# A change to a kernel

A Trainium2 kernel in raw Bass. Each change is traced through the code before it is run; then its result is given, and at the end why.

## The inputs

From the reference program:

~~~python
D_MODEL = 1024
BATCH = 1
SEQ = 4096
DEPTH = 2
N_A_LAYERS = DEPTH // 2
N_B_LAYERS = DEPTH - N_A_LAYERS
POOL_WINDOWS = (2, 4, 8, 16)
N_POOL_GROUPS = len(POOL_WINDOWS)
POOL_GROUP = D_MODEL // N_POOL_GROUPS
MAX_POOL = max(POOL_WINDOWS)
HEAD_DIM = 64
N_Q_HEADS = D_MODEL // HEAD_DIM
N_KV_HEADS = 4
Q_PER_KV = N_Q_HEADS // N_KV_HEADS
WINDOW = 128
BLOCK = 128
ROPE_THETA = 10000.0
N_GROUPS = 4
EXPERTS_PER_GROUP = 8
N_EXPERTS = N_GROUPS * EXPERTS_PER_GROUP
TOP_K_IN_GROUP = 2
D_EXPERT = 512
PLE_DIM = 256
EPS = 1e-6
kernel_name = 'yoco_pool_swa_sink_hier_moe_ple'
_drawn_inputs = setup_inputs
def setup_inputs(seed: int = 0) -> dict:
    key = jax.random.key(seed)
    ks = jax.random.split(key, 32)
    f32 = jnp.float32
    def nrm(k, shape, scale):
        return jax.random.normal(k, shape, f32) * scale
    D = D_MODEL
    QD = N_Q_HEADS * HEAD_DIM
    KD = N_KV_HEADS * HEAD_DIM
    positions = (jnp.arange(SEQ, dtype=jnp.int32)[None, :]
                 + jax.random.randint(ks[2], (BATCH, 1), 0, 1024, dtype=jnp.int32))
    return {
        'x': nrm(ks[0], (BATCH, SEQ, D), 1.0),
        'p': nrm(ks[1], (DEPTH, BATCH, SEQ, PLE_DIM), 1.0),
        'positions': positions,
        'g_mix': 1.0 + nrm(ks[3], (DEPTH, D), 0.05),
        'g_ffn': 1.0 + nrm(ks[4], (DEPTH, D), 0.05),
        'pool_w': nrm(ks[5], (N_A_LAYERS, N_POOL_GROUPS, POOL_GROUP, POOL_GROUP), POOL_GROUP ** -0.5),
        'pool_scale': 1.0 + nrm(ks[6], (N_A_LAYERS, D), 0.1),
        'g_kv': 1.0 + nrm(ks[7], (D,), 0.05),
        'w_k': nrm(ks[8], (D, KD), D ** -0.5),
        'w_v': nrm(ks[9], (D, KD), D ** -0.5),
        'w_q': nrm(ks[10], (N_B_LAYERS, D, QD), D ** -0.5),
        'w_o': nrm(ks[11], (N_B_LAYERS, QD, D), QD ** -0.5),
        'sinks': nrm(ks[12], (N_B_LAYERS, N_Q_HEADS), 0.5),
        'w_group_router': nrm(ks[13], (DEPTH, D, N_GROUPS), D ** -0.5),
        'b_group_router': nrm(ks[14], (DEPTH, N_GROUPS), 0.01),
        'w_expert_router': nrm(ks[15], (DEPTH, D, N_EXPERTS), D ** -0.5),
        'b_expert_router': nrm(ks[16], (DEPTH, N_EXPERTS), 0.01),
        'w_exp_gate': nrm(ks[17], (DEPTH, N_EXPERTS, D, D_EXPERT), D ** -0.5),
        'w_exp_up': nrm(ks[18], (DEPTH, N_EXPERTS, D, D_EXPERT), D ** -0.5),
        'w_exp_down': nrm(ks[19], (DEPTH, N_EXPERTS, D_EXPERT, D), D_EXPERT ** -0.5),
        'g_ple': 1.0 + nrm(ks[20], (DEPTH, D), 0.05),
        'w_ple_gate': nrm(ks[21], (DEPTH, D, D), D ** -0.5),
        'w_ple_up': nrm(ks[22], (DEPTH, PLE_DIM, D), 0.5 * PLE_DIM ** -0.5),
        'g_final': 1.0 + nrm(ks[23], (D,), 0.05),
    }
def setup_inputs(seed=0):
    import zlib
    import numpy as np
    out = dict(_drawn_inputs(seed))
    spreads = {}
    factors = {'g_kv': 4.008,
     'sinks': 24.594,
     'b_group_router': 3.15,
     'b_expert_router': 2.951,
     'g_ple': 5.188}
    for name, (base, spread) in spreads.items():
        noise = np.random.default_rng([zlib.crc32(name.encode()), seed]).standard_normal(out[name].shape)
        drawn = base * np.exp(spread * noise) if base else spread * noise
        out[name] = __import__('jax').numpy.asarray(drawn.astype(out[name].dtype))
    for name, factor in factors.items():
        out[name] = (out[name] * factor).astype(out[name].dtype)
    return out
~~~

## The kernel

This version passes the check below. Parts that the changes do not touch are left out, as marked.

~~~python
from contextlib import ExitStack
import numpy as np
import concourse.bass as bass
from concourse import mybir
F32 = mybir.dt.float32
BF16 = mybir.dt.bfloat16
I32 = mybir.dt.int32
U32 = mybir.dt.uint32
ALU = mybir.AluOpType
ACT = mybir.ActivationFunctionType
AX_X = mybir.AxisListType.X
P = 128
D = 1024
T = 4096
NT = T // P
KD = D // P
WINDOWS = (2, 4, 8, 16)
POOL_GROUP = D // len(WINDOWS)
TAIL = max(WINDOWS)
HEAD = 64
NQ = 16
NKV = 4
KVW = NKV * HEAD
NGRP = 4
EPG = 8
NE = NGRP * EPG
NLOG = NGRP + NE
F = 512
KF = F // P
PLE = 256
KPLE = PLE // P
EPS = 1e-6
NEG = -1.0e30
# ... lines 34 to 40 stand in the diff
        return
    eng.wait_ge(sem, value)
class Mem:
    def __init__(self, nc, tag, stack):
        self.nc, self.tag, self.stack = nc, tag, stack
        stack.enter_context(nc.cleanup_on_exit())
    def sb(self, name, shape, dt=F32):
        return self.stack.enter_context(self.nc.sbuf_tensor(f"{self.tag}_{name}", shape, dt))
    def ps(self, name, shape, dt=F32):
        return self.stack.enter_context(self.nc.psum_tensor(f"{self.tag}_ps_{name}", shape, dt))
    def sem(self, name):
        return self.nc.alloc_semaphore(f"{self.tag}_{name}")
    def sems(self, names):
        return [self.sem(n) for n in names.split()]
def row(vec):
    n = vec.shape[0]
    return vec.rearrange("(o n) -> o n", o=1).to_broadcast([P, n])
def mm3(pe, out, lhs_hi, lhs_lo, rhs_hi, rhs_lo, first, last):
    pe.matmul(out, lhs_hi, rhs_hi, start=first, stop=False)
    pe.matmul(out, lhs_hi, rhs_lo, start=False, stop=False)
    return pe.matmul(out, lhs_lo, rhs_hi, start=False, stop=last)
def constants_phase(nc, C):
    with ExitStack() as stack:
        m = Mem(nc, "cst", stack)
        keep = m.sb("keep", [P, 4, P])
        count = m.sb("count", [P, P])
        inv_count = m.sb("inv_count", [P, 4, P])
        filled, masked, band_ready = m.sems("filled masked band_ready")
        block = stack.enter_context(nc.Block())
        @block.gpsimd
        def _(pool):
            pool.memset(C.ident[:], 0.0).then_inc(filled, 1)
# ... lines 73 to 109 left out
        def _(dve):
            dve.wait_ge(masked, 17)
            dve.tensor_copy(C.ident_bf[:], C.ident[:]).then_inc(band_ready, 1)
# ... lines 113 to 117 left out
            dve.tensor_tensor(inv_count[:], inv_count[:], keep[:], ALU.mult).then_inc(band_ready, 1)
            dve.wait_ge(band_ready, 7)
            for g, w in enumerate(WINDOWS):
                dve.scalar_tensor_tensor(out=C.band[:, g, :], in0=keep[:, g, :], scalar=1.0 / w, in1=C.ident[:],
                                         op0=ALU.mult, op1=ALU.subtract).then_inc(band_ready, 1)
                dve.tensor_tensor(C.band_first[:, g, :], inv_count[:, g, :], C.ident[:],
                                  ALU.subtract).then_inc(band_ready, 1)
def load_router(nc, sp, A, m_wr, m_bias, layer, loaded):
    with nc.allow_non_contiguous_dma(reason="router columns, once"):
        sp.dma_start(m_wr[:, :, 0:NGRP],
                     A["w_group_router"][layer].rearrange("(k p) n -> p k n", p=P)).then_inc(loaded, 16)
        sp.dma_start(m_wr[:, :, NGRP:NLOG],
                     A["w_expert_router"][layer].rearrange("(k p) n -> p k n", p=P)).then_inc(loaded, 16)
        sp.dma_start(m_bias[:, 0:NGRP], row(A["b_group_router"][layer])).then_inc(loaded, 16)
        sp.dma_start(m_bias[:, NGRP:NLOG], row(A["b_expert_router"][layer])).then_inc(loaded, 16)
def pool_phase(nc, A, C):
    with ExitStack() as stack:
# ... lines 135 to 152 left out
        ps_pool = m.ps("pool", [P, KD, P])
        ps_mix = m.ps("mix", [P, D])
        ps_T = m.ps("T", [P, KD, P])
        ps_log = m.ps("log", [P, 512])
        loaded, folded, w_ready = m.sems("loaded folded w_ready")
        x_loaded, h1_stored, row_stored = ([m.sem(f"{n}{u}") for u in (0, 1)] for n in ("x_ld", "h1_st", "row_st"))
        ssx_done, msx_done, rsx_done, xn_done, pool_done, pooled_done, mix_done, h1_done = m.sems(
            "ssx_done msx_done rsx_done xn_done pool_done pooled_done mix_done h1_done")
        ssh_done, msh_done, rsh_done, hn_done, hi_done, lo_done, T_done, hnT_done, log_done, logits_done = m.sems(
            "ssh_done msh_done rsh_done hn_done hi_done lo_done T_done hnT_done log_done logits_done")
# ... lines 163 to 167 left out
        zeros_done, spare_filled = m.sems("zeros_done spare_filled")
        block = stack.enter_context(nc.Block())
        def steps(eng, step):
            step(0, 0, True, False)
            step(1, 1, True, True)
            with eng.Fori(1, NT // 2) as i:
# ... lines 174 to 177 left out
        def _(sp):
# ... lines 179 to 185 left out
            def step(t, u, mixer, router, more=True):
# ... lines 187 to 190 left out
                if router:
                    sp.wait_ge(lo_done, t)
                    sp.dma_start(row_t[t - 1], hrow[v][:]).then_inc(row_stored[v], 16)
                if mixer:
                    sp.wait_ge(h1_done, t + 1)
                    sp.dma_start(h1_t[t], h1[u][:]).then_inc(h1_stored[u], 16)
                    sp.dma_start(spare_t[t + (MAX_TILES + 1 - NT)], zeros[:]).then_inc(spare_filled, 16)
# ... lines 198 to 200 left out
            with sp.Fori(1, NT // 2 - 1) as i:
# ... lines 202 to 223 left out
        def _(act):
            def step(t, u, mixer, router):
# ... lines 226 to 229 left out
                if mixer:
# ... lines 231 to 235 left out
                    act.activation(xn[u][:], x[u][:], ACT.Copy, scale=rsx[:, u:u + 1]).then_inc(xn_done, 1)
                if router:
                    act.wait_ge(hn_done, t)
                    wait(act, row_stored[v], done(t - 3, v) if not isinstance(t, int) or t >= 3 else 0)
                    act.activation(hrow[v][:, 0:D], hn[v][:], ACT.Copy).then_inc(hi_done, 1)
                if mixer:
                    act.wait_ge(pool_done, t + 1)
                    wait(act, mix_done, t)
                    act.activation(pooled[:], ps_pool[:], ACT.Copy).then_inc(pooled_done, 1)
            steps(act, step)
        @block.vector
        def _(dve):
            dve.wait_ge(loaded, 16 * 8)
            for k in range(KD):
                g = k * P // POOL_GROUP
                dve.scalar_tensor_tensor(out=wpool[:, k, :], in0=wpool[:, k, :], scalar=g_mix[:, k:k + 1],
                                         in1=scale_row[:, g * POOL_GROUP:(g + 1) * POOL_GROUP],
                                         op0=ALU.mult, op1=ALU.mult).then_inc(w_ready, 1)
            def step(t, u, mixer, router):
                v = 1 - u
                if router:
                    dve.wait_ge(ssh_done, t)
                    dve.tensor_scalar(msh[:, v:v + 1], ssh[:, v:v + 1], 1.0 / D, EPS, ALU.mult, ALU.add).then_inc(msh_done, 1)
                if mixer:
                    dve.wait_ge(ssx_done, t + 1)
                    dve.tensor_scalar(msx[:, u:u + 1], ssx[:, u:u + 1], 1.0 / D, EPS, ALU.mult, ALU.add).then_inc(msx_done, 1)
                if router:
                    dve.wait_ge(rsh_done, t)
                    wait(dve, T_done, t - 2)
                    dve.scalar_tensor_tensor(out=hn[v][:], in0=h1[v][:], scalar=rsh[:, v:v + 1], in1=g_ffn[:],
                                             op0=ALU.mult, op1=ALU.mult).then_inc(hn_done, 1)
                    dve.wait_ge(hi_done, t)
                    dve.wait_ge(hn_done, t)
                    dve.tensor_tensor(hrow[v][:, D:2 * D], hn[v][:], hrow[v][:, 0:D], ALU.subtract).then_inc(lo_done, 1)
# ... lines 270 to 272 left out
                if mixer:
                    dve.wait_ge(mix_done, t + 1)
                    wait(dve, h1_stored[u], done(t - 2, u) if not isinstance(t, int) or t >= 2 else 0)
                    dve.tensor_tensor(h1[u][:], ps_mix[:], x[u][:], ALU.add).then_inc(h1_done, 1)
                if router:
                    dve.wait_ge(log_done, t)
                    dve.tensor_tensor(C.logits[:, bass.ds(t - 1, 1), :].rearrange("p a b -> p (a b)"), ps_log[:, 0:NLOG], bias[:],
# ... lines 280 to 282 left out
        def _(pe):
            pe.wait_ge(w_ready, KD)
            def step(t, u, mixer, router):
                v = 1 - u
                if mixer:
                    pe.wait_ge(xn_done, t + 1)
                    wait(pe, pooled_done, t)
                    first = isinstance(t, int) and t == 0
# ... lines 291 to 320 left out
def route_phase(nc, C, layer):
    with ExitStack() as stack:
        m = Mem(nc, f"rt{layer}", stack)
# ... lines 324 to 330 left out
        el = m.sb("el", [P, NT, NE])
# ... lines 332 to 336 left out
        one_hot = [m.sb(f"one_hot{c}", [P, NT, NE]) for c in (0, 1)]
        both = m.sb("both", [P, NT, NE])
        total = m.sb("total", [P, NT, NE])
        scan = [m.sb(f"scan{c}", [P, NT, NE]) for c in (0, 1)]
        tiles_i = m.sb("tiles_i", [P, NE], I32)
        tiles_f = [m.sb(f"tiles_f{c}", [P, NE]) for c in (0, 1, 2)]
        ends_f = m.sb("ends_f", [P, NE + 1])
# ... lines 344 to 351 left out
        is_hi = [m.sb(f"is_hi{c}", [P, B, MAX_TILES], BF16) for c in (0, 1)]
        token = [m.sb(f"token{c}", [P, B, 2, MAX_TILES], BF16) for c in (0, 1)]
        part = m.sb("part", [P, 2, MAX_TILES])
        ps_before = m.ps("before", [P, NT, NE])
        ps_total = m.ps("total", [P, NT, NE])
        ps_token = m.ps("token", [P, 512])
        s, e_in, e_out, ranked, summed, hot_done, token_done = m.sems(
            "dve_step exp_in exp_out ranked summed hot_done token_done")
# ... lines 360 to 367 left out
        def _(pe):
            pe.wait_ge(ranked, 1)
            for h in (0, 1):
                tt = slice(h * NT // 2, (h + 1) * NT // 2)
# ... lines 372 to 374 left out
            for b in range(2 * NT // B):
                pe.wait_ge(hot_done, b + 1)
                for j in range(B):
                    mm = pe.matmul(ps_token[:, 0:2 * MAX_TILES], is_lo[b % 2][:, j, :],
                                   token[b % 2][:, j, :, :].rearrange("p a b -> p (a b)"),
                                   start=b == 0 and j == 0, stop=b == 2 * NT // B - 1 and j == B - 1)
                mm.then_inc(token_done, 1)
        @block.vector
        def _(dve):
# ... lines 384 to 397 left out
            dve.tensor_tensor(ex[:], gl[:, :, 0:NGRP], gmax[:, :, 0:1].to_broadcast([P, NT, NGRP]),
                              ALU.subtract).then_inc(e_in, 1)
# ... lines 400 to 402 left out
            link(dve.tensor_scalar(pen[:], pen[:], -NEG, NEG, ALU.mult, ALU.add))
# ... lines 404 to 412 left out
            dve.tensor_tensor(ediff[:], emax[:, :, 1], emax[:, :, 0], ALU.subtract).then_inc(e_in, 1)
            for c in (0, 1):
                link(dve.tensor_copy(esel[:, c, :], eidx[:, :, c]))
                link(dve.tensor_tensor(one_hot[c][:], C.iota[:, 0:NE].unsqueeze(1).to_broadcast([P, NT, NE]),
                                       esel[:, c, :].unsqueeze(2).to_broadcast([P, NT, NE]), ALU.is_equal))
# ... lines 418 to 422 left out
            link(dve.tensor_tensor(den[:], den[:], esum[:], ALU.mult))
            link(dve.reciprocal(C.gates[:, 0, :], den[:]))
            link(dve.tensor_tensor(C.gates[:, 1, :], C.gates[:, 0, :], ediff[:], ALU.mult))
# ... lines 426 to 442 left out
            while step < NE:
                dve.tensor_copy(tiles_f[1 - b][:, 0:step], tiles_f[b][:, 0:step])
                link(dve.tensor_tensor(tiles_f[1 - b][:, step:NE], tiles_f[b][:, step:NE], tiles_f[b][:, 0:NE - step], ALU.add))
                b, step = 1 - b, 2 * step
            link(dve.memset(ends_f[:, 0:1], 0.0))
            link(dve.tensor_copy(ends_f[:, 1:NE + 1], tiles_f[b][:]))
            link(dve.tensor_copy(C.ends[:], ends_f[0:1, :]))
            link(dve.tensor_tensor(scan[a][:], scan[a][:], total[:], ALU.subtract))
            link(dve.tensor_tensor(scan[a][:], scan[a][:], ps_before[:], ALU.add))
            link(dve.scalar_tensor_tensor(out=scan[a][:], in0=ends_f[:, 0:NE].unsqueeze(1).to_broadcast([P, NT, NE]),
                                          scalar=float(P), in1=scan[a][:], op0=ALU.mult, op1=ALU.add))
            for c in (0, 1):
                link(dve.tensor_tensor(scan[1 - a][:], scan[a][:], one_hot[c][:], ALU.mult))
                link(dve.reduce_sum(slot_f[:, c, :], scan[1 - a][:], axis=AX_X))
            link(dve.tensor_copy(slot_i[:], slot_f[:]))
            link(dve.tensor_scalar(slot_f[:], slot_f[:], float(P), None, ALU.add))
            link(dve.tensor_copy(C.slot_row[:], slot_f[:]))
            flat = slot_i[:].rearrange("p c t -> p (c t)")
            link(dve.tensor_scalar(lo_i[:], flat, P - 1, None, ALU.bitwise_and))
            link(dve.tensor_scalar(hi_i[:], flat, 7, None, ALU.arith_shift_right))
            link(dve.tensor_copy(lo_f[:], lo_i[:]))
            link(dve.tensor_copy(hi_f[:], hi_i[:]))
            for b8 in range(2 * NT // B):
                w = b8 % 2
                cols = slice(b8 * B, (b8 + 1) * B)
                wait(dve, token_done, b8 - 1)
                t0 = b8 * B % NT
                dve.tensor_tensor(is_lo[w][:], C.iota[:].unsqueeze(1).to_broadcast([P, B, P]),
                                  lo_f[:, cols].unsqueeze(2).to_broadcast([P, B, P]), ALU.is_equal)
                link(dve.tensor_tensor(is_hi[w][:], C.iota[:, 0:MAX_TILES].unsqueeze(1).to_broadcast([P, B, MAX_TILES]),
                                       hi_f[:, cols].unsqueeze(2).to_broadcast([P, B, MAX_TILES]), ALU.is_equal))
                dve.tensor_scalar(token[w][:, :, 0, :], is_hi[w][:], C.lane[:, 0:1], None, ALU.mult)
                link(dve.tensor_tensor(token[w][:, :, 1, :], is_hi[w][:],
                                       C.iota[:, t0:t0 + B].unsqueeze(2).to_broadcast([P, B, MAX_TILES]), ALU.mult))
                dve.sem_inc(hot_done, 1)
            dve.wait_ge(token_done, 2 * NT // B)
            link(dve.tensor_copy(part[:].rearrange("p a b -> p (a b)"), ps_token[:, 0:2 * MAX_TILES]))
            link(dve.scalar_tensor_tensor(out=part[:, 0, :], in0=part[:, 1, :], scalar=float(P), in1=part[:, 0, :],
                                          op0=ALU.mult, op1=ALU.add))
            link(dve.tensor_copy(C.slot_token[:], part[:, 0, :]))
# ... lines 483 to 489 stand in the diff
        xrow = m.sb("xrow", [P, 2 * D], BF16)
        xT = m.sb("xT", [P, 2, KD, P], BF16)
        silu = m.sb("silu", [P, F])
        a32 = m.sb("a32", [P, F])
        a = m.sb("a", [P, 2, F], BF16)
# ... lines 495 to 509 stand in the diff
        block = stack.enter_context(nc.Block())
# ... lines 511 to 542 stand in the diff
                with act.Fori(first, end) as k:
                    act.wait_ge(gate_mm, k + 1)
                    act.activation(silu[:], ps_gate[:], ACT.Silu).then_inc(silu_done, 1)
                    store(k - 1, y_stored)
# ... lines 547 to 567 stand in the diff
                pool.sem_inc(token_seen, 1)
                pool.indirect_dma_start(xrow[:], None, C.hn_rows, bass.IndirectOffsetOnAxis(ap=token[:, 0:1], axis=0)).then_inc(gathered, 16)
            def tiles(e):
                first, end = bounds(pool, e)
                with pool.Fori(first, end) as k:
                    pool.wait_ge(xT_mm, k + 1)
                    gather(k + 1)
# ... lines 575 to 611 stand in the diff
                pe.wait_ge(gathered, 16 * k + 16)
                for h in (0, 1):
# ... lines 614 to 645 stand in the diff
def split_weights(nc, C, tag, gains, jobs):
    depth = 4
    with ExitStack() as stack:
        m = Mem(nc, tag, stack)
        width = max(job[2].shape[1] for job in jobs)
        raw = [m.sb(f"raw{i}", [P, width]) for i in range(depth)]
        raw_loaded = [m.sem(f"raw_loaded{i}") for i in range(depth)]
        gain_loaded, gain_done, hi_done, lo_done = m.sems("gain_loaded gain_done hi_done lo_done")
        block = stack.enter_context(nc.Block())
        @block.sync
        def _(sp):
            with nc.allow_non_contiguous_dma(reason="one gain per partition, once"):
                for vec, _, gain in gains:
                    sp.dma_start(gain, vec.rearrange("(k p) -> p k", p=P)).then_inc(gain_loaded, 16)
            for n, (sources, _, hi, _) in enumerate(jobs):
                wait(sp, lo_done, n - depth + 1)
                for parts, rows in sources:
                    sp.dma_start(raw[n % depth][parts, 0:hi.shape[1]], rows).then_inc(raw_loaded[n % depth], 16)
        loads = [0] * depth
        landed = []
        for n, (sources, _, _, _) in enumerate(jobs):
            loads[n % depth] += 16 * len(sources)
            landed.append(loads[n % depth])
        @block.scalar
        def _(act):
            wait(act, gain_done, len(gains))
            for n, (_, gain, hi, _) in enumerate(jobs):
                act.wait_ge(raw_loaded[n % depth], landed[n])
                act.activation(hi, raw[n % depth][:, 0:hi.shape[1]], ACT.Copy,
                               scale=1.0 if gain is None else gain).then_inc(hi_done, 1)
        @block.vector
        def _(dve):
            wait(dve, gain_loaded, 16 * len(gains))
            for _, factor, gain in gains:
                dve.tensor_scalar(gain, gain, factor, None, ALU.mult).then_inc(gain_done, 1)
            wait(dve, gain_done, len(gains))
            for n, (_, gain, hi, lo) in enumerate(jobs):
                dve.wait_ge(hi_done, n + 1)
                src = raw[n % depth][:, 0:hi.shape[1]]
                dve.scalar_tensor_tensor(out=lo, in0=src, scalar=1.0 if gain is None else gain, in1=hi,
                                         op0=ALU.mult, op1=ALU.subtract).then_inc(lo_done, 1)
def rotary_tables(nc, A, C, cos, sin):
# ... lines 688 to 696 left out
    with ExitStack() as stack:
# ... lines 698 to 702 left out
        loaded, step_done, ready = m.sems("loaded step_done ready")
# ... lines 704 to 714 left out
        def _(dve):
# ... lines 716 to 724 left out
            shape = [P, NT, nf]
            link(dve.tensor_tensor(sin[:], pos[:].unsqueeze(2).to_broadcast(shape), inv[:].unsqueeze(1).to_broadcast(shape), ALU.mult))
            link(dve.tensor_scalar(turns[:], sin[:], 1.0 / two_pi, magic, ALU.mult, ALU.add))
            link(dve.tensor_scalar(turns[:], turns[:], -magic, None, ALU.add))
            for c in (c1, c2, c3):
                link(dve.scalar_tensor_tensor(out=sin[:], in0=turns[:], scalar=-c, in1=sin[:], op0=ALU.mult, op1=ALU.add))
            link(dve.tensor_scalar(turns[:], sin[:], float(np.pi / 2), -two_pi, ALU.is_gt, ALU.mult))
# ... lines 732 to 734 left out
def done(t, u):
    return 16 * ((t - u) // 2 + 1) if isinstance(t, int) else t * 8 + (16 - 8 * u)
def combine_phase(nc, A, C, layer, out):
    qkv = layer == 0
    with ExitStack() as stack:
        m = Mem(nc, f"cb{layer}", stack)
# ... lines 741 to 743 left out
        gains = [(A["g_ple"][layer], 1.0, g_ple[:])]
        rows = lambda w, k: [(slice(0, P), w[k * P:(k + 1) * P, :])]
        jobs = [(rows(A["w_ple_gate"][layer], k), g_ple[:, k:k + 1], wg[:, 0, k, :], wg[:, 1, k, :]) for k in range(KD)]
        jobs += [(rows(A["w_ple_up"][layer], k), None, wu[:, 0, k, :], wu[:, 1, k, :]) for k in range(KPLE)]
# ... lines 748 to 760 left out
        split_weights(nc, C, f"cw{layer}", gains, jobs)
# ... lines 762 to 770 left out
        xT = [m.sb(f"xT{u}", [P, 2, KD, P], BF16) for u in (0, 1)]
# ... lines 772 to 786 left out
        ps_x = m.ps("x", [P, 2, KD, P], BF16)
        ps_p = m.ps("p", [P, 2, KPLE, P], BF16)
        ps = [m.ps(f"b{i}", [P, 512]) for i in range(5)]
        ps_gate, ps_up = (ps[0], ps[2]), (ps[1], ps[3])
        ps_q, ps_kv = (ps[4], ps[0]), ps[1]
        g_loaded = m.sem("g_loaded")
        h_ld, p_ld, y_ld, h3_st, o_st = ([m.sem(f"{n}{u}") for u in (0, 1)] for n in ("h_ld", "p_ld", "y_ld", "h3_st", "o_st"))
        slot_done, slot_seen, part_done, h2_done, ss2_done, ms2_done, rs2_done = m.sems("slot_done slot_seen part_done h2_done ss2_done ms2_done rs2_done")
        xh_done, xl_done, ph_done, pl_done, x_mm, xT_done, pT_done = m.sems("xh_done xl_done ph_done pl_done x_mm xT_done pT_done")
        gate_mm, up_mm, th_done, mid_done, h3_done = m.sems("gate_mm up_mm th_done mid_done h3_done")
        ss3_done, ms3_done, rs3_done, x3h_done, x3l_done, x3_mm, x3T_done = m.sems("ss3_done ms3_done rs3_done x3h_done x3l_done x3_mm x3T_done")
        q_mm, kv_mm, v_done, rot_mul, rot_add, o_done, q_st = m.sems("q_mm kv_mm v_done rot_mul rot_add o_done q_st")
        h_t = C.h_mid.rearrange("(t p) d -> t p d", p=P)
        p_t = A["p"][layer].rearrange("b (t p) d -> (b t) p d", p=P)
# ... lines 801 to 805 left out
        def steps(eng, step):
# ... lines 807 to 810 left out
            with eng.Fori(1, NT // 2 - 1) as i:
# ... lines 812 to 817 left out
        def _(sp):
            if not qkv:
                sp.dma_start(g_final[:], row(A["g_final"])).then_inc(g_loaded, 16)
            def step(s, u, load, head, mid_, tail):
                if load:
# ... lines 823 to 849 left out
        def _(pool):
            def step(s, u, load, head, mid_, tail):
                if load:
                    t = s + 2
                    wait(pool, h2_done, t - 1)
                    at = slice(t, t + 1) if isinstance(t, int) else bass.ds(t, 1)
# ... lines 856 to 858 left out
                    for c, y in enumerate((y0, y1)):
                        pool.indirect_dma_start(y[u][:], None, C.y_rows,
                                                bass.IndirectOffsetOnAxis(ap=slot[u][:, c:c + 1], axis=0)).then_inc(y_ld[u], 16)
# ... lines 862 to 871 left out
        def _(act):
            def step(s, u, load, head, mid_, tail):
# ... lines 874 to 880 left out
                if head:
# ... lines 882 to 884 left out
                    act.activation(ph[:, 0, :], p_in[v][:], ACT.Copy).then_inc(ph_done, 1)
# ... lines 886 to 889 left out
                if tail and qkv:
# ... lines 891 to 893 left out
                    act.activation(x3[:, 0, :], h3[v][:], ACT.Copy, scale=rs3[:, 0:1]).then_inc(x3h_done, 1)
                if head:
                    t = s + 1
                    act.wait_ge(rs2_done, t + 1)
                    act.activation(x[:, 0, :], h2[v][:], ACT.Copy, scale=rs2[:, 0:1]).then_inc(xh_done, 1)
                if mid_:
                    for h in (0, 1):
                        act.wait_ge(gate_mm, 2 * s + h + 1)
                        wait(act, mid_done, 2 * s + h - 1)
                        act.activation(th[:, h, :], ps_gate[h][:], ACT.Tanh, scale=0.5).then_inc(th_done, 1)
            steps(act, step)
        @block.vector
        def _(dve):
            if not qkv:
                dve.wait_ge(g_loaded, 16)
            def rotate(t, at, src, dst, heads, n, mm, mm_count, pairs):
                nf = HEAD // 2
                shape = [P, heads, nf]
# ... lines 912 to 916 left out
                dve.tensor_tensor(ra[:, 0:w].rearrange("p (h f) -> p h f", f=nf), src.rearrange("p (h f) -> p h f", f=nf),
                                  c.to_broadcast([P, 2 * heads, nf]), ALU.mult)
                s4 = src.rearrange("p (h two f) -> p h two f", two=2, f=nf)
                a4 = ra[:, 0:w].rearrange("p (h two f) -> p h two f", two=2, f=nf)
                b4 = rb[:, 0:w].rearrange("p (h two f) -> p h two f", two=2, f=nf)
                dve.tensor_tensor(b4[:, :, 0, :], s4[:, :, 1, :], sn.to_broadcast(shape), ALU.mult)
                dve.tensor_tensor(b4[:, :, 1, :], s4[:, :, 0, :], sn.to_broadcast(shape), ALU.mult).then_inc(rot_mul, 1)
                dve.wait_ge(rot_mul, 3 * t + n + 1)
                for half, op in ((0, ALU.subtract), (1, ALU.add)):
# ... lines 926 to 931 left out
                    last = dve.tensor_tensor(o, i0, i1, op)
                last.then_inc(rot_add, 1)
            def step(s, u, load, head, mid_, tail):
                v = 1 - u
                if tail:
                    t = s - 1
                    dve.wait_ge(ss3_done, t + 1)
                    dve.tensor_scalar(ms3[:], ss3[:], 1.0 / D, EPS, ALU.mult, ALU.add).then_inc(ms3_done, 1)
                if head:
# ... lines 941 to 944 left out
                    dve.scalar_tensor_tensor(out=h2[v][:], in0=y0[v][:], scalar=C.gates[:, 0, at], in1=hin[v][:],
                                             op0=ALU.mult, op1=ALU.add).then_inc(part_done, 1)
                    dve.wait_ge(part_done, t + 1)
                    dve.scalar_tensor_tensor(out=h2[v][:], in0=y1[v][:], scalar=C.gates[:, 1, at], in1=h2[v][:],
                                             op0=ALU.mult, op1=ALU.add).then_inc(h2_done, 1)
                    dve.wait_ge(ph_done, t + 1)
                    dve.tensor_tensor(ph[:, 1, :], p_in[v][:], ph[:, 0, :], ALU.subtract).then_inc(pl_done, 1)
                    dve.wait_ge(ss2_done, t + 1)
                    dve.tensor_scalar(ms2[:], ss2[:], 1.0 / D, EPS, ALU.mult, ALU.add).then_inc(ms2_done, 1)
                if tail and qkv:
                    t = s - 1
                    dve.wait_ge(x3h_done, t + 1)
                    dve.scalar_tensor_tensor(out=x3[:, 1, :], in0=h3[v][:], scalar=rs3[:, 0:1], in1=x3[:, 0, :],
                                             op0=ALU.mult, op1=ALU.subtract).then_inc(x3l_done, 1)
# ... lines 959 to 961 left out
                if tail and not qkv:
                    t = s - 1
                    dve.wait_ge(rs3_done, t + 1)
                    wait(dve, o_st[v], done(t - 2, v) if not isinstance(t, int) or t >= 2 else 0)
                    dve.scalar_tensor_tensor(out=o_out[v][:], in0=h3[v][:], scalar=rs3[:, 0:1], in1=g_final[:],
                                             op0=ALU.mult, op1=ALU.mult).then_inc(o_done, 1)
                if head:
                    t = s + 1
                    dve.wait_ge(xh_done, t + 1)
                    dve.scalar_tensor_tensor(out=x[:, 1, :], in0=h2[v][:], scalar=rs2[:, 0:1], in1=x[:, 0, :],
                                             op0=ALU.mult, op1=ALU.subtract).then_inc(xl_done, 1)
                def residual(h):
                    c = slice(512 * h, 512 * h + 512)
                    dve.wait_ge(th_done, 2 * s + h + 1)
                    dve.wait_ge(up_mm, 2 * s + h + 1)
                    wait(dve, h3_done, 2 * s + h - 1)
                    dve.scalar_tensor_tensor(out=mid[:, h, :], in0=th[:, h, :], scalar=1.0, in1=ps_up[h][:],
                                             op0=ALU.add, op1=ALU.mult).then_inc(mid_done, 1)
                    dve.wait_ge(mid_done, 2 * s + h + 1)
                    dve.scalar_tensor_tensor(out=h3[u][:, c], in0=mid[:, h, :], scalar=0.5, in1=h2[u][:, c],
                                             op0=ALU.mult, op1=ALU.add).then_inc(h3_done, 1)
                if mid_:
                    if qkv:
                        wait(dve, h3_st[u], done(s - 2, u) if not isinstance(s, int) or s >= 2 else 0)
                    residual(0)
                if head:
# ... lines 988 to 990 left out
                    dve.tensor_copy(xT[v][:], ps_x[:]).then_inc(xT_done, 1)
# ... lines 992 to 1003 left out
        def _(pe):
# ... lines 1005 to 1008 left out
            def step(s, u, load, head, mid_, tail):
                v = 1 - u
                if tail and qkv:
                    t = s - 1
                    pe.wait_ge(x3l_done, t + 1)
                    if mid_:
                        pe.wait_ge(xT_done, s + 1)
# ... lines 1016 to 1019 left out
                def gate_up(h):
# ... lines 1021 to 1024 left out
                    product(ps_gate[h][:], xT[u], wg, KD, c).then_inc(gate_mm, 1)
# ... lines 1026 to 1029 left out
                    product(ps_up[h][:], pT[u], wu, KPLE, c).then_inc(up_mm, 1)
                if mid_:
                    pe.wait_ge(xT_done, s + 1)
                    pe.wait_ge(pT_done, s + 1)
                    gate_up(0)
                if head:
# ... lines 1036 to 1038 left out
                    wait(pe, xT_done, t)
# ... lines 1040 to 1051 left out
                if tail and qkv:
# ... lines 1053 to 1055 left out
                    product(ps_q[0][:], x3T, wq, KD, slice(0, 512)).then_inc(q_mm, 1)
                    if mid_:
                        pe.wait_ge(th_done, 2 * s + 1)
                    product(ps_q[1][:], x3T, wq, KD, slice(512, 1024)).then_inc(q_mm, 1)
                    if mid_:
                        pe.wait_ge(mid_done, 2 * s + 1)
                    product(ps_kv[:], x3T, wkv, KD, slice(0, 512)).then_inc(kv_mm, 1)
            steps(pe, step)
def attention_phase(nc, A, C):
    NP = NQ // 2
    with ExitStack() as stack:
        m = Mem(nc, "att", stack)
        wo = m.sb("wo", [P, 2, KD, D], BF16)
        src = A["w_o"][0].rearrange("(jj s i e) n -> jj i s e n", jj=2, s=2, i=4)
# ... lines 1070 to 1100 left out
        loaded, fixed = m.sems("loaded fixed")
        q_ld, kv_ld, h3_ld, h4_st, row_st = ([m.sem(f"{n}{u}") for u in (0, 1)] for n in ("q_ld", "kv_ld", "h3_ld", "h4_st", "row_st"))
        turn_mm, qT_done, kT_done, v_done, mask_done = m.sems("turn_mm qT_done kT_done v_done mask_done")
        s_mm, top_open, mx_done, nmx_done, e_done, pT_mm, pT_done, pv_mm = m.sems("s_mm top_open mx_done nmx_done e_done pT_mm pT_done pv_mm")
        diff_done, esink_done, den_done, rden_done, o_done, oh_done, ol_done, oT_mm, oT_done = m.sems(
            "diff_done esink_done den_done rden_done o_done oh_done ol_done oT_mm oT_done")
        wo_mm, h4_done, ss_done, ms_done, rs_done, hn_done, hi_done, lo_done, hnT_mm, hnT_done, log_mm, log_done = m.sems(
# ... lines 1108 to 1125 left out
        def _(sp):
# ... lines 1127 to 1133 left out
            def step(s, u, load, attend, tail):
# ... lines 1135 to 1150 left out
                if tail:
                    t = s - 1
                    sp.wait_ge(lo_done, t + 1)
# ... lines 1154 to 1170 left out
        def _(act):
            def step(s, u, load, attend, tail):
                v = 1 - u
                if attend:
                    act.wait_ge(turn_mm, s + 1)
                    wait(act, s_mm, NP * s)
                    act.activation(qT[:], ps_s[:].rearrange("p a b c -> p (a b c)"), ACT.Copy).then_inc(qT_done, 1)
# ... lines 1178 to 1190 left out
                def tail_hi():
                    t = s - 1
                    act.wait_ge(hn_done, t + 1)
                    wait(act, row_st[v], done(t - 2, v) if not isinstance(t, int) or t >= 2 else 0)
                    act.activation(hrow[v][:, 0:D], hn[:], ACT.Copy).then_inc(hi_done, 1)
# ... lines 1196 to 1205 left out
                if tail:
# ... lines 1207 to 1209 left out
                    act.activation(hnT[:], ps_x[:], ACT.Copy).then_inc(hnT_done, 1)
                if attend:
# ... lines 1212 to 1215 left out
                    act.activation(o[:, 0, :], o32[:], ACT.Copy).then_inc(oh_done, 1)
            steps(act, step)
        @block.vector
        def _(dve):
            dve.wait_ge(loaded, 16 * 9)
            def step(s, u, load, attend, tail):
# ... lines 1222 to 1242 left out
                def top(c):
# ... lines 1244 to 1255 left out
                    dve.tensor_scalar(nmx[:, 2 * c:2 * c + 2], mx[:, 2 * c:2 * c + 2], -1.0, None, ALU.mult).then_inc(nmx_done, 1)
                def turned(c):
# ... lines 1258 to 1260 left out
                def tail_part(n):
                    t = s - 1
                    if n == 0:
                        dve.wait_ge(wo_mm, t + 1)
                        dve.wait_ge(h3_ld[v], done(t, v))
                        wait(dve, h4_st[v], done(t - 2, v) if not isinstance(t, int) or t >= 2 else 0)
                        dve.tensor_tensor(h4[v][:], ps_x[:], h3[v][:], ALU.add).then_inc(h4_done, 1)
                    if n == 1:
                        dve.wait_ge(ss_done, t + 1)
                        dve.tensor_scalar(ms[:], ss[:], 1.0 / D, EPS, ALU.mult, ALU.add).then_inc(ms_done, 1)
                    if n == 2:
                        dve.wait_ge(rs_done, t + 1)
                        wait(dve, hnT_mm, t)
                        dve.scalar_tensor_tensor(out=hn[:], in0=h4[v][:], scalar=rs[:, 0:1], in1=g_ffn[:],
                                                 op0=ALU.mult, op1=ALU.mult).then_inc(hn_done, 1)
                    if n == 3:
                        dve.wait_ge(hi_done, t + 1)
                        dve.wait_ge(hn_done, t + 1)
                        dve.tensor_tensor(hrow[v][:, D:2 * D], hn[:], hrow[v][:, 0:D], ALU.subtract).then_inc(lo_done, 1)
# ... lines 1280 to 1298 left out
                if attend:
# ... lines 1300 to 1306 left out
                    dve.tensor_tensor(o32[:].rearrange("p (n e) -> p n e", e=HEAD), ps_o[:],
                                      den[:].unsqueeze(2).to_broadcast([P, NQ, HEAD]), ALU.mult).then_inc(o_done, 1)
                    dve.wait_ge(oh_done, s + 1)
                    dve.wait_ge(o_done, s + 1)
                    dve.tensor_tensor(o[:, 1, :], o32[:], o[:, 0, :], ALU.subtract).then_inc(ol_done, 1)
# ... lines 1312 to 1403 left out
        self.ident_bf = m.sb("ident_bf", [P, P], BF16)
        self.before = m.sb("before", [P, P])
# ... lines 1406 to 1419 left out
        self.ends = m.sb("ends", [1, NE + 1], I32)
# ... lines 1421 to 1429 left out
        C = Shared(nc, stack)
# ... lines 1431 to 1440 left out
def kernel(**inputs):
# ... lines 1442 to 1445 left out
    for name in _INS:
        arrays[f"in_{name}"] = a = np.ascontiguousarray(inputs[name])
        A[name] = nc.dram_tensor(f"in_{name}", a.shape, mybir.dt.from_np(a.dtype), kind="ExternalInput").ap()
# ... lines 1449 to 1452 left out
~~~

## The check

Each version is built for the chip and then run in the instruction-level simulator with its race detector on. The run must end, and the outputs must be finite and agree with the reference within bounds. A version can fail by a data race, a semaphore race, a deadlock, NaN or inf, wrong values, a read of memory that it has not written, or a refusal by the build. The simulator fills memory that was never written with NaN and refuses most reads of bytes that still belong to an earlier tile.

## Change 1, to the kernel above

~~~diff
--- before.py
+++ after.py
@@ -34,7 +34,7 @@
 MAX_TILES = 2 * NT + NE
 WCHUNK = 2048
 NCHUNK = 3 * D * F // P // WCHUNK
-RAW = 3
+POOL_CHUNKS = 4
 INV_FREQ = (np.float32(10000.0) ** (-np.arange(0, HEAD, 2, dtype=np.float32) / np.float32(HEAD))).astype(np.float32)
 def wait(eng, sem, value):
     if isinstance(value, int) and value <= 0:
@@ -483,7 +483,7 @@
 def experts_phase(nc, A, C, layer):
     with ExitStack() as stack:
         m = Mem(nc, f"ex{layer}", stack)
-        raw = m.sb("raw", [P, RAW, WCHUNK])
+        raw = m.sb("raw", [P, NCHUNK, WCHUNK])
         w_hi = [m.sb(f"w_hi{u}", [P, NCHUNK * WCHUNK], BF16) for u in (0, 1)]
         w_lo = [m.sb(f"w_lo{u}", [P, NCHUNK * WCHUNK], BF16) for u in (0, 1)]
         token = m.sb("token", [P, 1], I32)
@@ -495,15 +495,15 @@
         aT = m.sb("aT", [P, 2, KF, P], BF16)
         y = m.sb("y", [P, D])
         ps_gate = m.ps("gate", [P, F])
-        ps_up = m.ps("up", [P, F])
+        ps_up = [m.ps(f"up{h}", [P, 512]) for h in (0, 1)]
         ps_xT = m.ps("xT", [P, 2, KD, P], BF16)
         ps_aT = m.ps("aT", [P, 2, KF, P], BF16)
         ps_y = m.ps("y", [P, D])
-        raw_loaded = [m.sem(f"raw_loaded{i}") for i in range(RAW)]
-        hi_done, lo_done, token_done, gathered, xT_mm, xT_done = m.sems("hi_done lo_done token_done gathered xT_mm xT_done")
-        gate_mm, silu_done, up_mm, a32_done, a_hi_done, a_done = m.sems("gate_mm silu_done up_mm a32_done a_hi_done a_done")
+        raw_loaded = [m.sem(f"raw_loaded{c}") for c in range(NCHUNK)]
+        hi_done, pool_lo, dve_lo, token_done, token_seen, gathered, xT_mm, xT_done = m.sems(
+            "hi_done pool_lo dve_lo token_done token_seen gathered xT_mm xT_done")
+        gate_mm, silu_done, up_mm, a_mul, a_done = m.sems("gate_mm silu_done up_mm a_mul a_done")
         aT_mm, aT_done, down_mm, y_done, y_stored, last_stored = m.sems("aT_mm aT_done down_mm y_done y_stored last_stored")
-        token_seen = m.sem("token_seen")
         halves = "l e (h k p) n -> (l e h) p k n"
         src = [A[n].rearrange(halves, p=P, k=WCHUNK // w) for n, w in (("w_exp_gate", F), ("w_exp_up", F), ("w_exp_down", D))]
         y_t = C.y_rows.rearrange("(t p) d -> t p d", p=P)
@@ -511,32 +511,37 @@
         def bounds(eng, e):
             return (eng.value_load(C.ends[0:1, bass.ds(e, 1)], min_val=0, max_val=MAX_TILES - 2),
                     eng.value_load(C.ends[0:1, bass.ds(e + 1, 1)], min_val=1, max_val=MAX_TILES - 1))
+        def wait_split(eng, e, c):
+            if c < POOL_CHUNKS:
+                eng.wait_ge(pool_lo, POOL_CHUNKS * e + c + 1)
+            else:
+                eng.wait_ge(dve_lo, (NCHUNK - POOL_CHUNKS) * e + c - POOL_CHUNKS + 1)
+        def lo_part(eng, e, u, c, lo_done):
+            eng.wait_ge(hi_done, NCHUNK * e + c + 1)
+            w = slice(c * WCHUNK, (c + 1) * WCHUNK)
+            eng.tensor_tensor(w_lo[u][:, w], raw[:, c, :], w_hi[u][:, w], ALU.subtract).then_inc(lo_done, 1)
         @block.sync
         def _(sp):
             def load(e, c):
                 part, half = divmod(c, 2)
-                s = src[part]
-                ap = s[layer * 2 * NE + 2 * e + half]
-                sp.dma_start(raw[:, c % RAW, :].rearrange("p (k n) -> p k n", k=ap.shape[1]), ap).then_inc(raw_loaded[c % RAW], 16)
-            for c in range(RAW):
+                ap = src[part][layer * 2 * NE + 2 * e + half]
+                sp.dma_start(raw[:, c, :].rearrange("p (k n) -> p k n", k=ap.shape[1]), ap).then_inc(raw_loaded[c], 16)
+            for c in range(NCHUNK):
                 load(0, c)
             with sp.Fori(0, NE - 1) as e:
-                for c in range(RAW, RAW + NCHUNK):
-                    sp.wait_ge(lo_done, NCHUNK * e + c - RAW + 1)
-                    load(e + c // NCHUNK, c % NCHUNK)
-            for c in range(RAW, NCHUNK):
-                sp.wait_ge(lo_done, NCHUNK * (NE - 1) + c - RAW + 1)
-                load(NE - 1, c)
+                for c in range(NCHUNK):
+                    wait_split(sp, e, c)
+                    load(e + 1, c)
         @block.scalar
         def _(act):
             def split(e, u, ends):
                 for c in range(NCHUNK):
-                    act.wait_ge(raw_loaded[c % RAW], 16 * (NCHUNK // RAW * e + c // RAW + 1))
+                    act.wait_ge(raw_loaded[c], 16 * (e + 1))
                     if ends is not None:
-                        act.wait_ge((gate_mm, up_mm, down_mm)[c // 2], ends)
-                    act.activation(w_hi[u][:, c * WCHUNK:(c + 1) * WCHUNK], raw[:, c % RAW, :], ACT.Copy).then_inc(hi_done, 1)
+                        act.wait_ge((gate_mm, up_mm, down_mm)[c // 2], ends * (1, 2, 2)[c // 2])
+                    act.activation(w_hi[u][:, c * WCHUNK:(c + 1) * WCHUNK], raw[:, c, :], ACT.Copy).then_inc(hi_done, 1)
             def store(k, stored):
-                act.wait_ge(y_done, k + 2)
+                act.wait_ge(y_done, 2 * k + 4)
                 act.dma_start(y_t[k + 1], y[:]).then_inc(stored, 16)
             def tiles(e):
                 first, end = bounds(act, e)
@@ -547,21 +552,18 @@
                 return end
             split(0, 0, None)
             split(1, 1, None)
+            end = tiles(0)
             with act.Fori(0, NE // 2 - 1) as i:
                 for u in (0, 1):
-                    end = tiles(2 * i + u)
                     split(2 * i + u + 2, u, end)
-            for e in (NE - 2, NE - 1):
-                end = tiles(e)
+                    end = tiles(2 * i + u + 1)
             store(end - 1, last_stored)
             act.wait_ge(last_stored, 16)
         @block.gpsimd
         def _(pool):
             def split(e, u):
-                for c in range(NCHUNK):
-                    pool.wait_ge(hi_done, NCHUNK * e + c + 1)
-                    w = slice(c * WCHUNK, (c + 1) * WCHUNK)
-                    pool.tensor_tensor(w_lo[u][:, w], raw[:, c % RAW, :], w_hi[u][:, w], ALU.subtract).then_inc(lo_done, 1)
+                for c in range(POOL_CHUNKS):
+                    lo_part(pool, e, u, c, pool_lo)
             def gather(k):
                 pool.tensor_copy(token[:], C.slot_token[:, bass.ds(k, 1)]).then_inc(token_done, 1)
                 pool.wait_ge(token_done, k + 1)
@@ -575,37 +577,51 @@
             gather(0)
             split(0, 0)
             split(1, 1)
+            tiles(0)
             with pool.Fori(0, NE // 2 - 1) as i:
                 for u in (0, 1):
-                    tiles(2 * i + u)
                     split(2 * i + u + 2, u)
-            for e in (NE - 2, NE - 1):
-                tiles(e)
+                    tiles(2 * i + u + 1)
+            tiles(NE - 1)
         @block.vector
         def _(dve):
+            def split(e, u):
+                for c in range(POOL_CHUNKS, NCHUNK):
+                    lo_part(dve, e, u, c, dve_lo)
             def take_x(k):
                 dve.wait_ge(xT_mm, k + 1)
                 dve.tensor_copy(xT[:], ps_xT[:]).then_inc(xT_done, 1)
-            dve.memset(y[:], 0.0).then_inc(y_done, 1)
-            take_x(0)
             def tiles(e):
                 first, end = bounds(dve, e)
                 with dve.Fori(first, end) as k:
                     dve.wait_ge(silu_done, k + 1)
-                    dve.wait_ge(up_mm, k + 1)
-                    dve.tensor_tensor(a[:, 0, :], silu[:], ps_up[:], ALU.mult).then_inc(a_hi_done, 1)
-                    dve.tensor_tensor(a32[:], silu[:], ps_up[:], ALU.mult).then_inc(a32_done, 1)
-                    dve.wait_ge(a_hi_done, k + 1)
-                    dve.wait_ge(a32_done, k + 1)
-                    dve.tensor_tensor(a[:, 1, :], a32[:], a[:, 0, :], ALU.subtract).then_inc(a_done, 1)
-                    dve.wait_ge(aT_mm, k + 1)
-                    dve.tensor_copy(aT[:], ps_aT[:]).then_inc(aT_done, 1)
+                    for h in (0, 1):
+                        c = slice(h * F // 2, (h + 1) * F // 2)
+                        dve.wait_ge(up_mm, 2 * k + h + 1)
+                        dve.tensor_tensor(a[:, 0, c], silu[:, c], ps_up[h][:, 0:F // 2], ALU.mult)
+                        dve.tensor_tensor(a32[:, c], silu[:, c], ps_up[h][:, 0:F // 2], ALU.mult).then_inc(a_mul, 1)
+                        dve.wait_ge(a_mul, 2 * k + h + 1)
+                        dve.tensor_tensor(a[:, 1, c], a32[:, c], a[:, 0, c], ALU.subtract).then_inc(a_done, 1)
+                    for h in (0, 1):
+                        j = slice(h * KF // 2, (h + 1) * KF // 2)
+                        dve.wait_ge(aT_mm, 2 * k + h + 1)
+                        dve.tensor_copy(aT[:, :, j, :], ps_aT[:, :, j, :]).then_inc(aT_done, 1)
                     take_x(k + 1)
-                    dve.wait_ge(down_mm, k + 1)
                     dve.wait_ge(y_stored, 16 * k + 16)
-                    dve.tensor_copy(y[:], ps_y[:]).then_inc(y_done, 1)
-            with dve.Fori(0, NE) as e:
-                tiles(e)
+                    for n in (0, 1):
+                        dve.wait_ge(down_mm, 2 * k + n + 1)
+                        c = slice(512 * n, 512 * n + 512)
+                        dve.tensor_copy(y[:, c], ps_y[:, c]).then_inc(y_done, 1)
+            dve.memset(y[:], 0.0).then_inc(y_done, 2)
+            take_x(0)
+            split(0, 0)
+            split(1, 1)
+            tiles(0)
+            with dve.Fori(0, NE // 2 - 1) as i:
+                for u in (0, 1):
+                    split(2 * i + u + 2, u)
+                    tiles(2 * i + u + 1)
+            tiles(NE - 1)
         @block.tensor
         def _(pe):
             def turn_x(k):
@@ -614,32 +630,41 @@
                     for j in range(KD):
                         mm = pe.transpose(ps_xT[:, h, j, :], xrow[:, h * D + j * P:h * D + (j + 1) * P], C.ident_bf[:])
                 mm.then_inc(xT_mm, 1)
+            def turn_a(k, h):
+                pe.wait_ge(a_done, 2 * k + h + 1)
+                for part in (0, 1):
+                    for j in range(h * KF // 2, (h + 1) * KF // 2):
+                        mm = pe.transpose(ps_aT[:, part, j, :], a[:, part, j * P:(j + 1) * P], C.ident_bf[:])
+                mm.then_inc(aT_mm, 1)
+            def into_f(ps, u, part, c):
+                for j in range(KD):
+                    w = slice((part * KD + j) * F + c.start, (part * KD + j) * F + c.stop)
+                    mm = mm3(pe, ps, xT[:, 0, j, :], xT[:, 1, j, :], w_hi[u][:, w], w_lo[u][:, w], j == 0, j == KD - 1)
+                return mm
             turn_x(0)
             def tiles(e, u):
                 first, end = bounds(pe, e)
                 with pe.Fori(first, end) as k:
                     pe.wait_ge(xT_done, k + 1)
-                    for part, ps, mm_done in ((0, ps_gate, gate_mm), (1, ps_up, up_mm)):
-                        pe.wait_ge(lo_done, NCHUNK * e + 2 * part + 2)
-                        for j in range(KD):
-                            w = slice((part * KD + j) * F, (part * KD + j + 1) * F)
-                            mm = mm3(pe, ps[:], xT[:, 0, j, :], xT[:, 1, j, :], w_hi[u][:, w], w_lo[u][:, w], j == 0, j == KD - 1)
-                        mm.then_inc(mm_done, 1)
+                    wait_split(pe, e, 1)
+                    into_f(ps_gate[:], u, 0, slice(0, F)).then_inc(gate_mm, 1)
+                    wait_split(pe, e, 3)
+                    for h in (0, 1):
+                        into_f(ps_up[h][:, 0:F // 2], u, 1, slice(h * F // 2, (h + 1) * F // 2)).then_inc(up_mm, 1)
+                    turn_a(k, 0)
                     turn_x(k + 1)
-                    pe.wait_ge(a_done, k + 1)
+                    turn_a(k, 1)
+                    wait_split(pe, e, NCHUNK - 1)
+                    pe.wait_ge(y_done, 2 * k + 2)
                     for h in (0, 1):
-                        for j in range(KF):
-                            mm = pe.transpose(ps_aT[:, h, j, :], a[:, h, j * P:(j + 1) * P], C.ident_bf[:])
-                    mm.then_inc(aT_mm, 1)
-                    pe.wait_ge(lo_done, NCHUNK * e + NCHUNK)
-                    pe.wait_ge(aT_done, k + 1)
-                    pe.wait_ge(y_done, k + 1)
-                    for n in (0, 1):
-                        for j in range(KF):
-                            w = slice(2 * KD * F + j * D + n * 512, 2 * KD * F + j * D + (n + 1) * 512)
-                            mm = mm3(pe, ps_y[:, n * 512:(n + 1) * 512], aT[:, 0, j, :], aT[:, 1, j, :], w_hi[u][:, w],
-                                     w_lo[u][:, w], j == 0, j == KF - 1)
-                    mm.then_inc(down_mm, 1)
+                        pe.wait_ge(aT_done, 2 * k + h + 1)
+                        for n in (0, 1):
+                            for j in range(h * KF // 2, (h + 1) * KF // 2):
+                                w = slice(2 * KD * F + j * D + n * 512, 2 * KD * F + j * D + (n + 1) * 512)
+                                mm = mm3(pe, ps_y[:, n * 512:(n + 1) * 512], aT[:, 0, j, :], aT[:, 1, j, :], w_hi[u][:, w],
+                                         w_lo[u][:, w], j == 0, j == KF - 1)
+                            if h == 1:
+                                mm.then_inc(down_mm, 1)
             with pe.Fori(0, NE // 2) as i:
                 for u in (0, 1):
                     tiles(2 * i + u, u)
~~~

### Trace

1. The hunks, in order.
   - Constants: `RAW = 3` goes and `POOL_CHUNKS = 4` comes.
   - Space: `raw` gets NCHUNK slots.
   - PSUM: `ps_up` becomes two tensors of one bank each.
   - Semaphores: `raw_loaded` becomes six; `lo_done` splits into `pool_lo` and `dve_lo`; `a_mul` replaces two.
   - Helpers: `wait_split` and `lo_part` are new.
   - SP: it loads chunk by chunk behind `wait_split`.
   - ACT: `up_mm` and `down_mm` count double, and the order of `tiles` and `split` is rotated.
   - Pool: it splits chunks 0 to 3, rotated likewise.
   - DVE: it splits chunks 4 and 5, works on `a`, `aT` and `y` by halves, and is rotated.
   - PE: `turn_a` runs by halves around `turn_x`, and the down product by halves of KF.

2. Does it fit? NCHUNK = 3·1024·512/128/2048 = 6. `raw` grows from 24 to 48 KiB per partition; `w_hi` and `w_lo` take 48 KiB each; xrow, xT, silu, a32, a, aT and y take 20 KiB. That is 164 KiB plus the constants, whose full list is left out; about 208 KiB is usable. PSUM: gate 1, up 2, xT 2 (4096 bytes), aT 1 (2·4·128·2 = 2048 bytes), y 2. That is 8 banks of 8.

3. Is the raw ring sound? Chunk c of expert e+1 loads after `wait_split(sp, e, c)`. For c = 1, e = 0 this is `pool_lo` 2; for c = 5 it is `dve_lo` 2·0+5-4+1 = 2. `lo_part` reads `raw` after `hi_done`, so ACT has also read the slot by then. `raw_loaded[c]` has one load in flight and ACT wants 16·(e+1). The ring is ordered.

4. Do the y counts agree? The memset adds 2, and each half copied adds 1. `store(k - 1)` waits for 2(k-1)+4 = 2k+2: 2 at k = 0, the memset; 4 at k = 1, both halves of tile 0. PE waits for 2k+2 before writing `ps_y`, which covers the copies of tile k-1. `then_inc(y_done, 2)` on a compute instruction is unusual: the Trainium skill's overview says compute semaphores count by 1. No printed line shows the builder refusing 2, so no refusal is claimed.

5. Are the two banks of `ps_y` kept apart? Bank 0 is finished at h = 1, n = 0, where `down_mm` becomes 2k+1. PE then writes columns 512 to 1023, the other bank, while DVE copies the first half. No bank is shared there. `ps_up[0]` and `ps_up[1]` are likewise separate banks.

6. Is `ps_aT` kept apart in the same way? It is one 2 KiB bank for both halves. At k = 0 PE waits for `a_done` 1, runs `turn_a(0, 0)`, raises `aT_mm` to 1, runs `turn_x(1)`, waits for `a_done` 2 and runs `turn_a(0, 1)`, which writes j = 2, 3. DVE raises `a_done` to 2, and only afterwards waits for `aT_mm` 1 and runs `dve.tensor_copy(aT[:, :, j, :], ps_aT[:, :, j, :])` for j = 0, 1. No wait of PE between the two `turn_a` calls stands for that copy: `turn_x` waits for `gathered`, and `turn_a(k, 1)` for an increment before the copy. So a PE write and a DVE read of the same bank in the same partitions are unordered. The Trainium skill's PSUM page says that two engines on one bank and quadrant collide even at disjoint columns. This is a finding at the first tile.

7. Is the `a` chain sound? `a[:, 0, c]` carries no increment, and the next DVE instruction raises `a_mul`. DVE is strict FIFO, and the wait on `a_mul` comes behind both. Tile k+1 rewrites `a` after `up_mm` 2k+3, which PE raises after its tile k transposes. `silu` is rewritten after `gate_mm` k+2, which PE reaches after `a_done` 2k+2. These reuses hold.

8. What does ACT wait for in the rotated `split`? The body is traced once. `end = tiles(0)` stands before `with act.Fori(0, NE // 2 - 1) as i`, and for u = 0 the body uses that value. The later `end = tiles(2 * i + u + 1)` for u = 1 rebinds a Python name after the u = 0 wait has been emitted. At i = 0 the wait is right: expert 0's end. At i = 1, u = 0, `split(4, 0, end)` still waits on expert 0's end, though `w_hi[0]` holds expert 2. The removed code set `end` in the same body just before each split.

9. Does another wait close this? ACT has just run `tiles(2)`, so it has seen `gate_mm` of expert 2's last tile, which covers chunks 0 and 1. It has not seen that tile's `up_mm` or `down_mm`; its last `store` stands only for the tile before. `raw_loaded` for expert 4 follows the splits of expert 3, which DVE and Pool make before `tiles(2)`. So ACT's writes of `w_hi[0]` chunks 2 to 5 are unordered with PE's reads in the up and down products. Two chunks of 2048 elements take near 4 µs at ScalarE's rate, and the up and down products run longer, so overlap is likely as well. This is a second race, on SBUF bytes.

10. Are u = 1 and the other engines better? For u = 1, `end` comes from `tiles(2i + 1)` in the same trip, which is right. DVE leaves a tile loop only after `down_mm` 2k+2, so its own w_lo writes are safe. Pool's w_lo writes lean on `hi_done`, so they inherit ACT's stale wait: chunks 2 and 3 of `w_lo[0]` can also race with the up product.

11. Do all engines run all 32 experts? i runs 0 to 14. Pool, DVE and ACT run `tiles(0)` and then 2i+u+1, from 1 to 30. Pool and DVE then run `tiles(NE - 1)`. ACT's removed lines `for e in (NE - 2, NE - 1)` have no successor: after the loop comes `store(end - 1, last_stored)`. So no silu is made for expert 31. If that expert has a tile, DVE waits for `silu_done` for ever and PE stops at `a_done`. The routing of 8192 choices over 32 experts makes an empty expert 31 unlikely. This hang lies at the end of the phase.

12. Weighing. The bank conflict on `ps_aT` can be met at the first tile of expert 0, and the stale `end` gives an unordered overwrite of `w_hi[0]` from expert 4. Both come long before the missing `tiles(NE - 1)` stops the run at expert 31. With the race detector on, the forecast is a data race reported first; the hang would be met if both races went unreported.

Verdict before the run: it fails with a data race (chance of passing: 2 in 100).

### Result

The version failed with a data race.

~~~text
PsumBankConflict: PSUM bank conflict (core 0): PE WRITE(ex0_ps_aT) and the earlier DVE READ(ex0_ps_aT) both use PSUM bank 5, partitions 0-31, and nothing orders them: the earlier instruction is DVE instruction #491 and engine PE is only synchronized with DVE instructions through #490.
Prior Instruction I-1737 : DVE TensorCopy wait:S[ex0_aT_mm]>=R[DVE_tmp_1722] out=[dt.bfloat16@ex0_aT_set:[[1024, 128], [512, 2], [1, 256]]] in=[dt.bfloat16@ex0_ps_aT_set:[[1024, 128], [512, 2], [1, 256]]]  update:S[ex0_aT_done]++1
Current Instruction I-2158 :  PE Matmult wait:S[ex0_a_done]>=R[PE_tmp_2155] out=[dt.bfloat16@ex0_ps_aT_set+256:[[1024, 128], [1, 128]]] in=[dt.bfloat16@all_ident_bf_set:[[128, 128], [1, 128]], dt.bfloat16@ex0_a_set+256:[[1024, 128], [1, 128]]] start_tensor_calc=True stop_tensor_calc=True is_transpose=True tile_size=(128, 128) tile_position=(0, 0) 
~~~

## Trying a fix

Step 6 found it: DVE #491 is the half-0 copy out of `ex0_ps_aT`; the PE write at `+256` is j = 2 in the same bank 5. PE needs `aT_done` 2k+1 first, since no bank is spare. Steps 8 and 11 name ACT's stale `end` and missing last tiles.

~~~diff
--- before.py
+++ after.py
@@ -553,9 +553,10 @@
             split(0, 0, None)
             split(1, 1, None)
-            end = tiles(0)
             with act.Fori(0, NE // 2 - 1) as i:
                 for u in (0, 1):
+                    end = tiles(2 * i + u)
                     split(2 * i + u + 2, u, end)
-                    end = tiles(2 * i + u + 1)
+            for e in (NE - 2, NE - 1):
+                end = tiles(e)
             store(end - 1, last_stored)
             act.wait_ge(last_stored, 16)
@@ -654,4 +655,5 @@
                     turn_a(k, 0)
                     turn_x(k + 1)
+                    pe.wait_ge(aT_done, 2 * k + 1)
                     turn_a(k, 1)
                     wait_split(pe, e, NCHUNK - 1)
~~~

PE's second `turn_a` now follows DVE's first copy, which needs only `aT_mm` 2k+1, so no cycle forms; the next tile is covered by `aT_done` 2k+2. ACT binds `end` beside each split and runs expert 31, in the same tile and split order as Pool and DVE. No space is added. What remains is a hidden fault in the new halves or in the increment by 2, which the counts do not show. Chance of passing: 88 in 100.

The patched version passed the check.

The pass confirms that no reported hazard or hang remains; the patched version was not run on a chip. The added wait cures the bank fault and gives up the overlap of PE's second-half transposes with DVE's first copy. "since no bank is spare" holds for whole banks only: columns 256 to 511 of each `ps_up` bank are unused and could have held half 1. The ACT edit restores the old loop text, with the order of `tiles` and `split` unchanged, and no run tested it alone.

## Why change 1 failed

The deciding rule is the Trainium skill's PSUM page: two engines must not touch the same bank and quadrant at once, even at disjoint columns. Before the change one `aT_mm` followed all the transposes, and `pe.wait_ge(aT_done, k + 1)` came before the down product, and so before the next transposes. A run on a chip would go wrong whenever the two accesses overlap, with `PSUM_COLLISION` and wrong data. Not run on a chip.

The trace in hindsight. The forecast was right. Step 6 decided it, with the same write, read and missing wait that the message names.

The counts recheck: 164 KiB before the constants, 8 banks, `aT` in the sixth bank (bank 5), ACT's experts 1 to 30 after `tiles(0)`.

Steps 8 to 11 named two more faults, neither reported by the run. The patched version has neither: it binds `end` just before each `split` in the same trip, and it runs `tiles(e)` for NE - 2 and NE - 1.

Step 4's doubt about `then_inc(y_done, 2)` is settled for the builder and the check, since the patched version keeps that line and passed.

Step 2 left the constants open because their list is left out. The fit is settled by the run getting that far. Step 9's overlap time and step 11's routing remark are estimates.

To carry over. When a PSUM tile's hand-over between TensorE and VectorE is split into halves, check whether the halves share a bank and a quadrant; if they do, the write of the second half and the read of the first must be ordered, even though their columns differ. Either the write waits for that read, as in the patch, or the read waits for both writes, as before the change.
